# A change to a kernel

A Trainium2 kernel in raw Bass. Each change is traced through the code before it is run; then its result is given, and at the end why.

## The inputs

From the reference program:

~~~python
D_MODEL = 1024
BATCH = 1
SEQ = 1024
DEPTH = 2
DEC_BATCH = 8
DEC_SEQ = 16
PAST_LEN = 256
CHUNK = 64
HGRN_BLOCK = 16
N_AB = (DEPTH + 1) // 2
N_C = DEPTH // 2
H_A = 8
HD_A = 64
W_A = H_A * HD_A
LORA_W = 64
LORA_A = 64
LORA_G = 128
A_COLS = 3 * W_A + LORA_W + LORA_A + LORA_G
A_SPLITS = (W_A, 2 * W_A, 3 * W_A, 3 * W_A + LORA_W, 3 * W_A + LORA_W + LORA_A)
LNX_EPS = 64e-5
H_B = 16
HD_B = 64
W_B = H_B * HD_B
G_B = 2
N_B = 128
CONV_W = 4
XBC = W_B + 2 * G_B * N_B
B_COLS = W_B + XBC + H_B
IN_AB = A_COLS + B_COLS
MIX_AB = W_A + W_B
H_C = 8
DK_C = 128
DV_C = 128
W_C = H_C * DK_C
IN_C = 4 * W_C
D_FF = -(-8 * D_MODEL // (3 * 256)) * 256
kernel_name = 'rwkv7_mamba2_hgrn2_streaming_encoder_step'
~~~

The reference program's inputs, by name, type and shape:

~~~text
x_prompt: float32 [1, 1024, 1024]
x_sample: float32 [8, 16, 1024]
state_rwkv: float32 [8, 1, 8, 64, 64]
state_rwkv_shift: float32 [8, 1, 1792]
state_ssm: float32 [8, 1, 16, 64, 128]
state_conv: float32 [8, 1, 3, 1536]
state_hgrn: float32 [8, 1, 8, 128, 128]
c_prompt: float32 [1, 1024]
c_sample: float32 [8, 1024]
norm_mix_w: float32 [2, 1024]
norm_ffn_w: float32 [2, 1024]
norm_out_w: float32 [1024]
ada_w: float32 [2, 1024, 6144]
ada_b: float32 [2, 6144]
w_in_ab: float32 [1, 1024, 4368]
w_out_ab: float32 [1, 1536, 1024]
mu_a: float32 [1, 1792]
w0: float32 [1, 512]
w2: float32 [1, 64, 512]
a0: float32 [1, 512]
a2: float32 [1, 64, 512]
g2: float32 [1, 128, 512]
k_k: float32 [1, 512]
k_a: float32 [1, 512]
r_k: float32 [1, 8, 64]
lnx_w: float32 [1, 512]
lnx_b: float32 [1, 512]
conv_w: float32 [1, 4, 1536]
conv_b: float32 [1, 1536]
dt_bias: float32 [1, 16]
a_log: float32 [1, 16]
d_skip: float32 [1, 16]
norm_b_w: float32 [1, 1024]
w_in_c: float32 [1, 1024, 4096]
w_out_c: float32 [1, 1024, 1024]
lb_param: float32 [1, 1024]
norm_c_w: float32 [1, 1024]
w_gate: float32 [2, 1024, 2816]
w_up: float32 [2, 1024, 2816]
w_down: float32 [2, 2816, 1024]
~~~

## The kernel

This version passes the check below. Parts that the changes do not touch are left out, as marked.

~~~python
import math
from contextlib import ExitStack, contextmanager
import concourse.bass as bass
from concourse import mybir
F32 = mybir.dt.float32
F32R = mybir.dt.float32r
ACT = mybir.ActivationFunctionType
ALU = mybir.AluOpType
ds = bass.ds
P = 128
D = 1024
KD = D // P
TP = 1024
NS, LS = 8, 16
T = TP + NS * LS
# ... lines 16 to 18 left out
CH = 384
# ... lines 20 to 24 left out
FF = 2816
KF = FF // P
KACT = 12
# ... lines 28 to 52 left out
def bc(ap, axis, n):
    ap = ap.unsqueeze(axis)
    shape = list(ap.shape)
    shape[axis] = n
    return ap.to_broadcast(shape)
class Phase:
# ... lines 59 to 70 left out
    def sems(self, names):
        new = [self.nc.alloc_semaphore(f"{self.name}_{n}") for n in names.split()]
        self.own_sems += new
        return new
# ... lines 75 to 267 left out
        ins = nc.tensor.matmul(out[32 * u:32 * u + SEQS, :], g.scT[:, k, :], w[:, u * GW:(u + 1) * GW],
                               start=(k == 0), stop=(k == KD - 1))
# ... lines 270 to 280 left out
class Later:
    RING = 2
# ... lines 283 to 346 left out
class Norm:
    def __init__(self, nc, g, ph, ring, layer, which, sq, tail=True, room=None):
        self.nc, self.g, self.ring, self.sq, self.tail = nc, g, ring, sq, tail
        self.sc, self.sh = g.scale[:, layer, which, :, :], g.modcol(layer, 3 * which)
# ... lines 351 to 357 left out
    def sums(self, pe, chunks):
        for c in chunks:
# ... lines 360 to 363 left out
            parts = (self.g.sumsq, self.sq) if self.tail else (self.g.sumsq,)
# ... lines 365 to 368 left out
    def first_tiles(self, pe):
        ring, g = self.ring, self.g
        lo, hi = range(KD // 2), range(KD // 2, KD)
        def columns(chunks, k):
            pe.wait_ge(self.ready, k + 1)
        def products(u, ks, chunks, before=None):
# ... lines 375 to 433 left out
        for out, c0, c1, lo, hi, shape in pieces:
# ... lines 435 to 446 left out
class Ring:
    def __init__(self, nc, g, ph, kt):
        self.nc = nc
        self.raw, self.first_in, self.first = g.raw, g.first_in, 16 * g.firsts
# ... lines 451 to 454 left out
        self.raw_in, self.hi_half, self.split, self.mult, self.used = (names[i:i + 2] for i in range(0, 10, 2))
        self.held, self.half_split = names[10], names[11:]
    def load(self, sp, s, u, kt, src, at, cols=P):
# ... lines 458 to 465 left out
    def first_half_high(self, act, kt):
        lo = slice(0, kt // 2)
        act.wait_ge(self.first_in, self.first)
        self.nc.scalar.copy(self.wH[:, 0, lo], self.raw[:, 0, lo]).then_inc(self.half_split[0], 1)
    def first_half_low(self, dve, kt):
        lo = slice(0, kt // 2)
# ... lines 472 to 474 left out
    def split_step(self, pool, s, u, kt, cols=P, by_half=False, others=False):
        nc = self.nc
        raw, wH, wL = (t[:, u, 0:kt, 0:cols] for t in (self.raw, self.wH, self.wL))
# ... lines 478 to 485 left out
        if by_half:
            lo, hi = slice(0, kt // 2), slice(kt // 2, kt)
# ... lines 488 to 500 left out
    def multiply(self, pe, s, u, kt, xH, xL, before=None, rows=P, wide=False, by_half=False, ks=None):
# ... lines 502 to 508 left out
        def parts(chunks, k):
# ... lines 510 to 513 left out
        ins = self.products(u, kt, ks, range(NCH), xH, xL, parts, rows, wide)
        if ks[-1] == kt - 1:
            ins.then_inc(self.mult[u], 1)
    def products(self, u, kt, ks, chunks, xH, xL, before=None, rows=P, wide=False):
# ... lines 518 to 546 left out
def project_gates(nc, g, weights):
    n_steps = NC_ // 2
    with Phase(nc, "in_c") as ph:
        ring = Ring(nc, g, ph, KD)
        acc, mult, used = ring.acc, ring.mult, ring.used
# ... lines 552 to 570 left out
        def _(pool):
# ... lines 572 to 588 left out
            for i, m in enumerate(LEVELS):
                v = sums[:, 2 + i, :].rearrange("p (m u c) -> p m u c", u=2, c=m)
                lo, hi, nb = v[:, :, 0, :], v[:, :, 1, :], P // (2 * m)
# ... lines 592 to 651 left out
        def _(dve):
            stt = nc.vector.scalar_tensor_tensor
            norm.vector(dve)
            for n in range(NC_):
                u, h = n % 2, n % HC
                if n in FORGET:
# ... lines 658 to 666 left out
                    stt(log[:, u, :], raw_f[:, :], 0.0, log[:, u, :], ALU.min, ALU.subtract).then_inc(log_done, 1)
# ... lines 668 to 676 left out
def project_mixers(nc, g, A):
# ... lines 678 to 680 left out
    with Phase(nc, "in_ab") as ph:
        ring = Ring(nc, g, ph, KD)
        acc, mult, used = ring.acc, ring.mult, ring.used
# ... lines 684 to 687 left out
        (stored0, stored1, zeroed, whole, copied, mixed_, taken, shifted, tap, conv_done, silu_done, gate_done) = ph.sems(
# ... lines 689 to 696 left out
        small_in, = ph.sems("small_in")
# ... lines 698 to 729 left out
        def _(act):
# ... lines 731 to 764 left out
            for n in range(NAB):
# ... lines 766 to 768 left out
                if n in GATE:
                    if waiting is not None:
# ... lines 771 to 778 left out
                if waiting is not None:
# ... lines 780 to 858 left out
class GatedAdd:
    def __init__(self, nc, g, ph, ring, gate, sq):
        self.nc, self.g, self.ring, self.gate, self.sq = nc, g, ring, gate, sq
        self.tmp = ph.sb("tmp", [P, 2, NS * LS])
        self.added, self.sq_done, self.sum_done = ph.sems("added sq_done sum_done")
    def vector(self, dve, s, u, first, before, last):
# ... lines 865 to 868 left out
        for lo, hi, part, m in ((0, two, acc[:, u, 0:2, 0:CH], CH),
                                (two, TP, acc[:, u, 2:3, 0:TP - two], TP - two)):
# ... lines 871 to 877 left out
        nc.vector.tensor_tensor(self.tmp[:, u, :].rearrange("p (s t) -> p s t", t=LS),
                                acc[:, u, 2, TP - two:CH].rearrange("p (s t) -> p s t", t=LS),
                                gs, ALU.mult).then_inc(self.ring.used[u], 1)
        dve.wait_ge(self.ring.used[u], s + 1)
# ... lines 882 to 891 left out
def mixer_out(nc, g, weights, parts, gate, name, following):
    kt = max(parts)
    with Phase(nc, name) as ph:
# ... lines 895 to 898 left out
        hi_done, lo_done = ph.sems("hi_done lo_done")
# ... lines 900 to 905 left out
        def _(sp):
# ... lines 907 to 912 left out
            sp.wait_ge(ring.split[0], half * len(parts))
# ... lines 914 to 940 left out
        def _(dve):
            for k0, n, first in table:
                for k in range(n):
                    dve.wait_ge(hi_done, k0 + k + 1)
                    nc.vector.tensor_tensor(aL[:, k, :], g.act[:, k0 + k, :], aH[:, k, :].bitcast(F32),
                                            ALU.subtract).then_inc(lo_done, 1)
                if first == 0:
                    nc.vector.memset(g.sumsq[:, :], 0.0)
                last = first == table[-1][2]
# ... lines 950 to 958 left out
HALF = KD // 2
SLOTS = 4
B11, B21, T1, T2, B22, T3, T4, FAR_0, FAR_1 = range(9)
BX, BY, BZ, BV, BFAR1, BFAR2, BSUM = range(7)
class Mixed:
    def __init__(self, nc, g, ph, layer, which, halves, out1, out2, room, room2, tail=True):
        self.nc, self.g, self.N, self.out, self.tail, self.sq = nc, g, len(halves), (out1, out2), tail, room2[:, 0:T]
        self.first_in, self.first = g.first_in, 16 * g.firsts
        self.BH, self.BL = (ph.sb(n, [P, 7, HALF, CH], F32R) for n in ("BH", "BL"))
        self.hH, self.hL = (ph.sb(n, [P, KD, CH + SHIFTS + 2], F32R) for n in ("hH", "hL"))
        self.WH, self.WL = (ph.sb(n, [P, SLOTS, HALF, P], F32R) for n in ("WH", "WL"))
        self.S = ph.sb("S", [P, 2, HALF, P])
        self.diffs = [r.rearrange("p (k c) -> p k c", c=CH) for r in (room, room2)]
# ... lines 972 to 975 left out
        self.sc, self.sh = g.scale[:, layer, which, :, :], g.modcol(layer, 3 * which)
        self.halves = halves
        self.A11, self.A12, self.A21, self.A22 = (
            [g.raw[:, n, k * HALF:k * HALF + h, :] for h in halves] for n in range(2) for k in range(2))
        (self.raw1_in, self.raw2_in, self.b_hi, self.t_hi, self.h_hi, self.b_lo, self.t_lo, self.h_lo, self.diff_half,
         self.diff_set, self.ms_step, self.samples_ready, self.sq_done, self.sums_mm, self.ln_done, self.rstd_done) = ph.sems(
            "raw1_in raw2_in b_hi t_hi h_hi b_lo t_lo h_lo diff_half "
            "diff_set ms_step samples_ready sq_done sums_mm ln_done rstd_done")
        self.a11_hi, self.a12_hi, self.s1_hi, self.s2_hi, self.s4_hi, self.a22_hi, self.s3_hi, self.a21_hi = ph.sems(
            "a11_hi a12_hi s1_hi s2_hi s4_hi a22_hi s3_hi a21_hi")
        self.a11_lo, self.a12_lo, self.s1_lo, self.s2_lo, self.s4_lo, self.a22_lo, self.s3_lo, self.a21_lo = ph.sems(
            "a11_lo a12_lo s1_lo s2_lo s4_lo a22_lo s3_lo a21_lo")
        self.s1_set, self.s2_set, self.s4_set, self.s3_set = ph.sems("s1_set s2_set s4_set s3_set")
        (self.p1_mm, self.p2_mm, self.p5_mm, self.p6_mm, self.p3_mm, self.p7_mm, self.p4_mm, self.far1b_mm, self.far1_mm,
         self.far2b_mm, self.far2_mm) = ph.sems("p1_mm p2_mm p5_mm p6_mm p3_mm p7_mm p4_mm far1b_mm far1_mm far2b_mm far2_mm")
        (self.p1_copied, self.u2_copied, self.u3_copied, self.c11_done, self.c12_half, self.c12_done, self.c22_done,
         self.c21_done, self.near1, self.near2, self.far1_out, self.far2_out, self.far1_added, self.far2_added) = ph.sems(
# ... lines 993 to 996 left out
            return
        sp.wait_ge(self.s3_set, j)
        self.load(sp, 0, j, src, self.raw1_in)
    def load2(self, sp, j, src):
        if j:
            sp.wait_ge(self.s3_set, j)
            sp.wait_ge(self.a21_lo, j)
        self.load(sp, 1, j, src, self.raw2_in)
    def load(self, sp, n, j, src, loaded):
        for k in range(2):
            sp.dma_start(self.g.raw[:, n, k * HALF:k * HALF + self.halves[j]], src(k)).then_inc(loaded, 16)
    def low(self, pool, slot, src, hi, n, lo):
        h = self.halves[n - 1]
        pool.wait_ge(hi, n)
        self.nc.gpsimd.tensor_tensor(self.WL[:, slot, 0:h], src, self.WH[:, slot, 0:h].bitcast(F32), ALU.subtract).then_inc(lo, 1)
    def sums(self, pool, j):
        tt, S, h = self.nc.gpsimd.tensor_tensor, self.S, self.halves[j]
# ... lines 1014 to 1016 left out
        tt(S[:, 0, 0:h], self.A21[j], self.A22[j], ALU.add).then_inc(self.s1_set, 1)
# ... lines 1018 to 1020 left out
        tt(S[:, 1, 0:h], S[:, 0, 0:h], self.A11[j], ALU.subtract).then_inc(self.s2_set, 1)
    def differences(self, pool, j):
        tt, S, h = self.nc.gpsimd.tensor_tensor, self.S, self.halves[j]
        pool.wait_ge(self.s2_lo, j + 1)
        tt(S[:, 1, 0:h], self.A12[j], S[:, 1, 0:h], ALU.subtract).then_inc(self.s4_set, 1)
        pool.wait_ge(self.s1_lo, j + 1)
        tt(S[:, 0, 0:h], self.A11[j], self.A21[j], ALU.subtract).then_inc(self.s3_set, 1)
    def samples_high(self, act):
        copy, at = self.nc.scalar.copy, CH - NS * LS
        act.wait_ge(self.ms_step, 1)
        copy(self.hH[:, :, at:CH], self.ms).then_inc(self.ms_step, 1)
        for a, n in ((CH, SEQS), (CH + SEQS, SHIFTS - SEQS)):
            copy(self.hH[:, :, a:a + n], self.sh[:, :, 0:n]).then_inc(self.ms_step, 1)
    def pool_first(self, pool):
        low, S = self.low, self.S
# ... lines 1036 to 1043 stand in the diff
        low(pool, 2, S[:, 0], self.s1_hi, 1, self.s1_lo)
        low(pool, 3, S[:, 1], self.s2_hi, 1, self.s2_lo)
        self.differences(pool, 0)
        low(pool, 2, S[:, 1], self.s4_hi, 1, self.s4_lo)
        low(pool, 1, S[:, 0], self.s3_hi, 1, self.s3_lo)
    def pool_group(self, pool, j):
        low, S, h = self.low, self.S, self.halves[j]
        pool.wait_ge(self.raw1_in, 32 * j)
        low(pool, 2, self.A11[j], self.a11_hi, j + 1, self.a11_lo)
        low(pool, 3, self.A12[j], self.a12_hi, j + 1, self.a12_lo)
        self.sums(pool, j)
        low(pool, 0, S[:, 0, 0:h], self.s1_hi, j + 1, self.s1_lo)
        low(pool, 1, S[:, 1, 0:h], self.s2_hi, j + 1, self.s2_lo)
        self.differences(pool, j)
# ... lines 1058 to 1064 stand in the diff
                before(k)
            for w, lows in ((self.WH, (0, 1)), (self.WL, (0,))):
                for low in lows:
                    ins = self.nc.tensor.matmul(self.acc[:, bank, 0:n], w[:, slot, k, :], x(low, k),
                                                start=start and k == 0 and w is self.WH and low == 0,
                                                stop=stop and k == h - 1 and w is self.WL, skip_group_check=True)
        return ins
    def mixed(self, slot, bank, which, **more):
        return self.product(slot, bank, lambda low, k: (self.BH, self.BL)[low][:, which, k, :], **more)
    def far(self, slot, bank, half, first, n=CH + SHIFTS, **more):
        return self.product(slot, bank, lambda low, k: (self.hH, self.hL)[low][:, half * HALF + k, 0:n],
                            start=first, stop=not first, n=n, **more)
    def token_sums(self, pe, c):
# ... lines 1078 to 1081 left out
        parts = (self.g.sumsq, self.sq) if self.tail else (self.g.sumsq,)
# ... lines 1083 to 1086 left out
    def pe_first(self, pe):
        mixed, far = self.mixed, self.far
        pe.wait_ge(self.a11_lo, 1)
        mixed(2, BX, B11, stop=False, before=lambda k: pe.wait_ge(self.b_lo, k + 1)).then_inc(self.p1_mm, 1)
        pe.wait_ge(self.a12_lo, 1)
        mixed(3, BY, B21, before=lambda k: pe.wait_ge(self.b_lo, HALF + k + 1)).then_inc(self.p2_mm, 1)
        pe.wait_ge(self.samples_ready, 1)
        far(2, BFAR1, 0, True, before=lambda k: pe.wait_ge(self.h_lo, k + 1)).then_inc(self.far1b_mm, 1)
        far(3, BFAR1, 1, False, before=lambda k: pe.wait_ge(self.h_lo, HALF + k + 1)).then_inc(self.far1_mm, 1)
        pe.wait_ge(self.a22_lo, 1)
        far(0, BFAR2, 1, True).then_inc(self.far2b_mm, 1)
        pe.wait_ge(self.a21_lo, 1)
        far(1, BFAR2, 0, False).then_inc(self.far2_mm, 1)
        self.token_sums(pe, 0)
        pe.wait_ge(self.s1_lo, 1)
        mixed(2, BZ, T1, before=lambda k: pe.wait_ge(self.t_lo, k // 2 + 1)).then_inc(self.p5_mm, 1)
# ... lines 1103 to 1106 left out
        mixed(3, BX, T2, start=False, stop=False, before=lambda k: pe.wait_ge(self.t_lo, 3 + k // 2)).then_inc(self.p6_mm, 1)
        pe.wait_ge(self.s4_lo, 1)
        mixed(2, BV, B22, before=lambda k: pe.wait_ge(self.b_lo, 2 * HALF + k + 1)).then_inc(self.p3_mm, 1)
        pe.wait_ge(self.c11_done, 1)
        mixed(0, BY, T4, before=lambda k: pe.wait_ge(self.t_lo, 5 + k // 2)).then_inc(self.p4_mm, 1)
        pe.wait_ge(self.s3_lo, 1)
        pe.wait_ge(self.u2_copied, 1)
        mixed(1, BX, T3, start=False, before=lambda k: pe.wait_ge(self.t_lo, 7 + k // 2)).then_inc(self.p7_mm, 1)
    def pe_group(self, pe, j, n=CH + SHIFTS, fresh=lambda name: None):
# ... lines 1116 to 1119 left out
        mixed(2, BX, B11, stop=False, h=h, before=fresh(B11)).then_inc(self.p1_mm, 1)
        pe.wait_ge(self.a12_lo, j + 1)
        pe.wait_ge(self.c21_done, j)
        mixed(3, BY, B21, h=h, before=fresh(B21)).then_inc(self.p2_mm, 1)
        pe.wait_ge(self.far1_out, j)
        far(3, BFAR1, 1, True, n=n, h=h, before=fresh(FAR_1)).then_inc(self.far1b_mm, 1)
        far(2, BFAR1, 0, False, n=n, h=h, before=fresh(FAR_0)).then_inc(self.far1_mm, 1)
        pe.wait_ge(self.s1_lo, j + 1)
        pe.wait_ge(self.c22_done, j)
        mixed(0, BZ, T1, h=h, before=fresh(T1)).then_inc(self.p5_mm, 1)
        pe.wait_ge(self.s2_lo, j + 1)
        pe.wait_ge(self.p1_copied, j + 1)
        mixed(1, BX, T2, start=False, stop=False, h=h, before=fresh(T2)).then_inc(self.p6_mm, 1)
        pe.wait_ge(self.s4_lo, j + 1)
        pe.wait_ge(self.c12_done, j)
        mixed(2, BV, B22, h=h, before=fresh(B22)).then_inc(self.p3_mm, 1)
        pe.wait_ge(self.a22_lo, j + 1)
        pe.wait_ge(self.far2_out, j)
        far(3, BFAR2, 1, True, n=n, h=h).then_inc(self.far2b_mm, 1)
        pe.wait_ge(self.s3_lo, j + 1)
        pe.wait_ge(self.u2_copied, j + 1)
        mixed(0, BX, T3, start=False, h=h, before=fresh(T3)).then_inc(self.p7_mm, 1)
        pe.wait_ge(self.c11_done, j + 1)
        mixed(3, BY, T4, h=h, before=fresh(T4)).then_inc(self.p4_mm, 1)
        pe.wait_ge(self.a21_lo, j + 1)
        far(1, BFAR2, 0, False, n=n, h=h).then_inc(self.far2_mm, 1)
    def high(self, slot, src, hi):
        self.nc.scalar.copy(self.WH[:, slot, 0:src.shape[1]], src).then_inc(hi, 1)
    def scaled(self, out, src, k, signal):
        self.nc.scalar.activation(out, src, ACT.Copy, scale=self.sc[:, k, 0:1]).then_inc(signal, 1)
# ... lines 1150 to 1157 left out
    def take_p1(self, act, j):
        act.wait_ge(self.p1_mm, j + 1)
        self.nc.scalar.copy(self.out[0][:, 0:CH], self.acc[:, BX, 0:CH]).then_inc(self.p1_copied, 1)
    def take_u2(self, act, j):
        act.wait_ge(self.p6_mm, j + 1)
        self.nc.scalar.copy(self.out[0][:, CH:2 * CH], self.acc[:, BX, 0:CH]).then_inc(self.u2_copied, 1)
    def take_u3(self, act, j):
        act.wait_ge(self.p7_mm, j + 1)
        self.nc.scalar.copy(self.out[1][:, 0:CH], self.acc[:, BX, 0:CH]).then_inc(self.u3_copied, 1)
    def act_first(self, act):
        nc, g, high, S = self.nc, self.g, self.high, self.S
# ... lines 1169 to 1174 stand in the diff
                                 bias=g.eps[:, 0:1], scale=1.0 / D).then_inc(self.ln_done, 1)
        act.wait_ge(self.first_in, self.first)
        high(2, self.A11[0], self.a11_hi)
        high(3, self.A12[0], self.a12_hi)
        self.direct(B11, 0, 0)
        self.direct(B21, 1, 0)
        self.samples_high(act)
        far_high(0)
        act.wait_ge(self.raw2_in, 32)
# ... lines 1184 to 1189 stand in the diff
            nc.scalar.activation(self.sq, g.xT[:, KD - 1, :], ACT.Square).then_inc(self.sq_done, 1)
        act.wait_ge(self.s1_set, 1)
        act.wait_ge(self.far1b_mm, 1)
        high(2, S[:, 0], self.s1_hi)
        self.of_difference(act, T1, 0)
# ... lines 1195 to 1198 left out
        log_sum(0)
        self.of_difference(act, T2, 1)
        act.wait_ge(self.p5_mm, 1)
# ... lines 1202 to 1210 stand in the diff
        act.wait_ge(self.far2_mm, 1)
        act.wait_ge(self.s3_set, 1)
        high(1, S[:, 0], self.s3_hi)
        self.act_ahead(act, 1)
        self.of_difference(act, T3, 3)
        log_sum(2)
        act.wait_ge(self.ln_done, NCH)
        nc.scalar.activation(self.rstd[:, :], self.rstd[:, :], ACT.Exp, scale=-0.5).then_inc(self.rstd_done, 1)
    def act_ahead(self, act, j):
        act.wait_ge(self.raw1_in, 32 * j)
        act.wait_ge(self.p3_mm, j)
        self.high(2, self.A11[j], self.a11_hi)
    def act_second(self, act, j):
# ... lines 1224 to 1230 stand in the diff
        high(0, S[:, 0, 0:h], self.s1_hi)
        act.wait_ge(self.far2_mm, j)
        act.wait_ge(self.s2_set, j + 1)
# ... lines 1234 to 1252 stand in the diff
            self.nc.vector.scalar_tensor_tensor(
                self.BL[:, which, k, :], self.g.xT[:, half * HALF + k, c * CH:(c + 1) * CH], self.sc[:, half * HALF + k, 0:1],
                self.BH[:, which, k, :].bitcast(F32), ALU.mult, ALU.subtract).then_inc(self.b_lo, 1)
    def low_of_difference(self, dve, which, n):
        for h in range(2):
            dve.wait_ge(self.t_hi, 2 * n + h + 1)
            self.nc.vector.tensor_tensor(
                self.BL[:, which, 2 * h:2 * h + 2, :], self.diffs[which == T3][:, 2 * h:2 * h + 2, :],
                self.BH[:, which, 2 * h:2 * h + 2, :].bitcast(F32), ALU.subtract).then_inc(self.t_lo, 1)
    def minus_diff(self, room, half, c):
# ... lines 1263 to 1267 left out
    def dve_first(self, dve):
        tt, ms, at = self.nc.vector.tensor_tensor, self.ms, CH - NS * LS
        diff, diff2 = self.diffs
        tt(ms.rearrange("p k (s t) -> p k s t", t=LS), self.g.xT[:, :, TP:T].rearrange("p k (s t) -> p k s t", t=LS),
           bc(self.sc[:, :, 1:SEQS], 3, LS), ALU.mult).then_inc(self.ms_step, 1)
# ... lines 1273 to 1279 left out
        for k in range(KD):
            dve.wait_ge(self.h_hi, k + 1)
            self.nc.vector.scalar_tensor_tensor(
                self.hL[:, k, 0:TP - 2 * CH], self.g.xT[:, k, 2 * CH:TP], self.sc[:, k, 0:1],
                self.hH[:, k, 0:TP - 2 * CH].bitcast(F32), ALU.mult, ALU.subtract).then_inc(self.h_lo, 1)
        dve.wait_ge(self.diff_half, 1)
# ... lines 1286 to 1291 left out
        self.low_of_difference(dve, T2, 1)
        dve.wait_ge(self.t_lo, 4)
        self.minus_diff(diff, 1, 0)
        dve.wait_ge(self.diff_half, 2)
        self.minus_diff(diff2, 1, 1)
        self.low_of_difference(dve, T4, 2)
        self.low_of_difference(dve, T3, 3)
        dve.wait_ge(self.rstd_done, 1)
    def add_c11(self, dve, j):
        v = self.out[0][:, 0:CH]
# ... lines 1302 to 1315 stand in the diff
        self.nc.vector.tensor_tensor(v, v, self.rstd[:, 0:2 * CH], ALU.mult).then_inc(self.near1, 1)
    def take2(self, dve, j):
        tt, out = self.nc.vector.tensor_tensor, self.out[1]
        dve.wait_ge(self.u3_copied, j + 1)
        tt(out[:, CH:2 * CH], out[:, 0:CH], self.acc[:, BZ, 0:CH], ALU.add).then_inc(self.c22_done, 1)
        dve.wait_ge(self.p4_mm, j + 1)
        tt(out[:, 0:CH], out[:, 0:CH], self.acc[:, BY, 0:CH], ALU.add).then_inc(self.c21_done, 1)
    def weigh2(self, dve, j):
        tt, v = self.nc.vector.tensor_tensor, self.out[1][:, 0:2 * CH]
        dve.wait_ge(self.c21_done, j + 1)
        tt(v, v, self.rstd[:, 0:2 * CH], ALU.mult).then_inc(self.near2, 1)
    def take_far(self, dve, j, n):
        tt, out, bank = self.nc.vector.tensor_tensor, self.out[n], (BFAR1, BFAR2)[n]
        out_done, bias = (self.far1_out, self.far2_out)[n], self.bias[:, n, :]
        dve.wait_ge((self.far1_mm, self.far2_mm)[n], j + 1)
        tt(out[:, 2 * CH:T], self.acc[:, bank, 0:CH], self.rstd[:, 2 * CH:T], ALU.mult)
        self.nc.vector.tensor_copy(bias, self.acc[:, bank, CH:CH + SHIFTS]).then_inc(out_done, 1)
        dve.wait_ge(out_done, j + 1)
        v = out[:, TP:T].rearrange("p (s t) -> p s t", t=LS)
# ... lines 1335 to 1341 stand in the diff
    first_q = [sum(parts[:p]) for p in range(len(parts))]
    PAIRS_OUT = KD // 2
    n_down = PAIRS_OUT * len(parts)
    halves = [HALF] * N + [parts[i // PAIRS_OUT] for i in range(n_down)]
    G = N + n_down
    part_of = lambda j: divmod(j - N, PAIRS_OUT)
    units_to = [0]
    for h in parts:
        for name in FRESH:
            units_to.append(units_to[-1] + h)
    first_unit = lambda p, name: units_to[p * len(FRESH) + FRESH.index(name)]
    with Phase(nc, f"ffn{layer}") as ph:
        gated, up_room = ph.sb("gated", [P, T]), ph.sb("up", [P, HALF * CH])
        up, extra, sq_room = up_room[:, 0:T], up_room[:, T:T + CH], ph.sb("sq", [P, HALF * CH])
        even = g.sumsq
# ... lines 1357 to 1379 stand in the diff
                w = A[name][layer].rearrange("(k p) n -> p k n", p=P)
                return lambda k: w[:, k * HALF:(k + 1) * HALF, j * P:(j + 1) * P]
            def down_weights(j, n):
                p, pair = part_of(j)
                rows = A["w_down"][layer][first_q[p] * 2 * P:(first_q[p] + parts[p]) * 2 * P,
                                          (2 * pair + n) * P:(2 * pair + n + 1) * P]
                return lambda k: rows.rearrange("(q k p) n -> k p q n", p=P, k=2)[k]
            def load1(j):
                if j < G:
                    m.load1(sp, j, up_weights("w_gate", j) if j < N else down_weights(j, 0))
# ... lines 1390 to 1392 left out
            def store(j):
                q, odd = divmod(j, 2)
                put = lambda name, src, signal: sp.dma_start(g.hidden[name, q], src).then_inc(signal, 16)
                if odd:
                    sp.wait_ge(hidden_done, j + 1)
                    put(B21, up[:, chunk(0)], odd_stored)
                    put(B22, up[:, chunk(1)], odd_stored)
                    put(FAR_1, up[:, chunk(2)], odd_stored)
                    sp.wait_ge(t_done, 4 * q + 4)
                    put(T3, even[:, chunk(1)], mixed_stored)
                    put(T2, extra, mixed_stored)
                    put(T4, even[:, chunk(0)], mixed_stored)
                else:
                    sp.wait_ge(hidden_done, j + 1)
                    put(B11, even[:, chunk(0)], even_stored)
# ... lines 1408 to 1445 stand in the diff
                load_first(g, sp, following)
        @block.gpsimd
        def _(pool):
            m.pool_first(pool)
            for j in range(1, G):
                m.pool_group(pool, j)
        @block.tensor
        def _(pe):
            def fresh_of(j):
# ... lines 1455 to 1457 left out
                def units(name):
                    return lambda k: pe.wait_ge(u_lo, first_unit(p, name) + k + 1)
# ... lines 1460 to 1466 left out
        def _(act):
# ... lines 1468 to 1472 left out
            def take_u3(j):
                if j > N:
# ... lines 1475 to 1479 left out
                m.take_u3(act, j)
            def free1(act, j):
                if j <= N:
# ... lines 1483 to 1519 stand in the diff
                    silu(0)
                elif j <= N:
                    silu(j - 1)
                    take_u3(j - 1)
                    m.act_second(act, j)
# ... lines 1525 to 1532 stand in the diff
            tt, stt = nc.vector.tensor_tensor, nc.vector.scalar_tensor_tensor
            def multiply(j):
                q, odd = divmod(j, 2)
# ... lines 1536 to 1545 left out
                if odd:
                    dve.wait_ge(even_stored, 48 * (q + 1))
                    tt(even[:, chunk(1)], up[:, chunk(1)], even[:, chunk(1)], ALU.subtract).then_inc(t_done, 1)
                    tt(extra, up[:, chunk(1)], extra, ALU.subtract).then_inc(t_done, 1)
                    dve.wait_ge(t_done, 4 * q + 3)
# ... lines 1551 to 1562 stand in the diff
                dve.wait_ge(done, j + 1)
                stt(g.xT[:, at, 0:two], m.out[n][:, 0:two], gate[:, at, 0:1], g.xT[:, at, 0:two], ALU.mult, ALU.add
                    ).then_inc(near, 1)
            def add_far(j, n):
                at, bank, i = 2 * part_of(j)[1] + n, (BFAR1, BFAR2)[n], 2 * (j - N) + n
                dve.wait_ge((m.far1_mm, m.far2_mm)[n], j + 1)
                stt(g.xT[:, at, two:TP], acc[:, bank, 0:TP - two], gate[:, at, 0:1], g.xT[:, at, two:TP], ALU.mult, ALU.add)
                if i >= 2:
                    dve.wait_ge(added, i - 1)
                else:
                    dve.wait_ge(hidden_done, N)
                tt(by_seq(tmp[:, n, :]), by_seq(acc[:, bank, TP - two:CH]), bc(gate[:, at, 1:SEQS], 2, LS), ALU.mult
                   ).then_inc((m.far1_out, m.far2_out)[n], 1)
                dve.wait_ge((m.far1_out, m.far2_out)[n], j + 1)
                tt(g.xT[:, at, TP:T], g.xT[:, at, TP:T], tmp[:, n, :], ALU.add).then_inc(added, 1)
            def square(j, n):
                at = 2 * part_of(j)[1] + n
                if part_of(j)[0] == len(parts) - 1 and at < KD - 1:
                    dve.wait_ge(added, 2 * (j - N) + n + 1)
# ... lines 1582 to 1584 left out
                    tt(sq, g.xT[:, at, :], g.xT[:, at, :], ALU.mult).then_inc(squared, 1)
# ... lines 1586 to 1588 left out
            m.take_far(dve, 0, 0)
            m.add_c12(dve, 0)
            m.take_far(dve, 0, 1)
            m.weigh1(dve, 0)
            m.take2(dve, 0)
            m.weigh2(dve, 0)
            multiply(0)
            for j in range(1, G):
# ... lines 1597 to 1623 stand in the diff
                    multiply(j)
                if j == N:
                    dve.wait_ge(mixed_stored, 48 * NQ)
                    nc.vector.memset(g.sumsq[:, :], 0.0)
                if j >= N:
# ... lines 1629 to 1631 left out
def write_y(nc, g, weight, y_prompt, y_sample):
    with Phase(nc, "out") as ph:
        RING, BANKS = 4, 3
# ... lines 1635 to 1640 left out
        w_in, sq_done, summed, ln_done, rstd_done, turned, scaled = ph.sems(
            "w_in sq_done summed ln_done rstd_done turned scaled")
        outs = ph.sems("out0 out1 out2 out3")
# ... lines 1644 to 1648 left out
        def _(act):
            nc.scalar.preload_act_table_set("natural_log_exp_and_others")
            nc.scalar.activation(sq[:, :], g.xT[:, KD - 1, :], ACT.Square).then_inc(sq_done, 1)
            act.wait_ge(summed, 1)
            nc.scalar.activation(rstd[:, :], ss[:, 0:NT], ACT.Ln, bias=g.eps[:, 0:1], scale=1.0 / D).then_inc(ln_done, 1)
            act.wait_ge(ln_done, 1)
            nc.scalar.activation(rstd[:, :], rstd[:, :], ACT.Exp, scale=-0.5).then_inc(rstd_done, 1)
# ... lines 1656 to 1673 left out
        def _(dve):
            dve.wait_ge(w_in, 16)
            dve.wait_ge(rstd_done, 1)
            for t in range(NT):
                dve.wait_ge(turned, t + 1)
                if t >= RING:
                    dve.wait_ge(outs[t % RING], 16 * (t // RING))
# ... lines 1681 to 1683 left out
        def _(sp):
            sp.dma_start(w_row[:, :], weight.rearrange("(o n) -> o n", o=1).to_broadcast([P, D])).then_inc(w_in, 16)
            for t in range(NT):
                sp.wait_ge(scaled, t + 1)
                sp.dma_start(yp[t] if t < NTP else ys, rows[:, t % RING, :]).then_inc(outs[t % RING], 16)
            for u in range(RING):
                sp.wait_ge(outs[u], 16 * ((NT + RING - 1 - u) // RING))
# ... lines 1691 to 1702 left out
    def wait(self, sem, n=1, k=None):
# ... lines 1704 to 1715 left out
PAIRS = HA // 2
SUB = 64
def rwkv_tiles(nc, g, A, S, S_samples):
    with Phase(nc, "rwkv") as ph:
        def arr(name):
            return ph.sb(name, [P, PAIRS, P])
        room = g.act[:, PAIRS:KACT, :].rearrange("p a b -> p (a b)")
        used = [0]
# ... lines 1724 to 1760 left out
        (loaded0, loaded1, weights_in, lora_in, lora_mm, sig_done, a_done,
         gl_done, kk_done, kk2_done, ss_mm, kk_max, kk_ln, kinv_done, kkn_done, c_done, cprev_done, exps_done, am1, am2,
         kmod_done, ba_done, rk1, rk_done, dec_done, ar_done, tilde_done, bonus_mm, bonus_done) = ph.sems(
# ... lines 1764 to 1766 left out
        (masks_done, gram_mm, A_mm, gram_k_mm, gram_out, A_out, gram_k_out, T0_done, S1_mm, S1_out, S2_mm, S2_out,
# ... lines 1768 to 1770 left out
         out_done, states_set, RT_mm, RT_out, e_done, gl_mm, rows_in, rows_mm, states_in) = ph.sems(
# ... lines 1772 to 1803 left out
        def _(act):
# ... lines 1805 to 1849 left out
            def exps(u):
# ... lines 1851 to 1853 left out
                nc.scalar.activation(kk2[:, :, :], kk2[:, :, :], ACT.Exp, scale=-0.5).then_inc(kinv_done, 1)
# ... lines 1855 to 1860 left out
                nc.scalar.activation(sig[:, :, :], sig[:, :, :], ACT.Exp, scale=-KAPPA).then_inc(exps_done, 1)
# ... lines 1862 to 1870 left out
            def norm(c):
# ... lines 1872 to 1875 left out
                nc.scalar.activation(sq[:, :, :], sq[:, :, :], ACT.Exp, scale=-0.5).then_inc(rs_done, 1)
# ... lines 1877 to 2166 left out
        def _(pe):
# ... lines 2168 to 2236 left out
            def square(t):
                for q in range(2):
                    N, A1 = gram_b[:, t % 2, q, :, 0, :], A_low[:, q, 0, :, :]
# ... lines 2240 to 2477 left out
def between(nc, g, A, rw_S, rw_S_samples, early, decays, rwkv_out, shift_out, conv_out):
# ... lines 2479 to 2614 left out
        S, S_samples = keep("mb_S", [P, 2, WB]), keep("mb_S_samples", [P, NS, WB])
# ... lines 2616 to 2629 left out
def mamba_tiles(nc, g, A, S, S_samples, decays, shared, xbc, first_x, states_in, ssm_out, following):
    with Phase(nc, "mamba") as ph:
# ... lines 2632 to 2764 left out
        def _(dve):
# ... lines 2766 to 2788 left out
            def weigh(u):
                dve.wait_ge(xT, u + 1)
                if u:
                    dve.wait_ge(intra_mm, u)
                    dve.wait_ge(xde_done, u)
                for i in range(2):
                    ins = tt(xd[:, heads(i), :], by_head(bank[:, 4 + i, :]), bc(decays.tok[:, 0, u, heads(i)], 2, HDB),
                             ALU.mult)
                ins.then_inc(xd_done, 1)
# ... lines 2798 to 3031 left out
HC = 8
# ... lines 3033 to 3036 left out
def hgrn(nc, g, A, out_p, out_s, following):
    with Phase(nc, "hgrn") as ph:
# ... lines 3039 to 3047 left out
        S = arr("S", 2)
        room = g.act[:, HC:KACT, :].rearrange("p a b -> p (a b)")
# ... lines 3050 to 3089 left out
        def halves(ap, m):
# ... lines 3091 to 3518 left out
    g.xT = sb("xT", [P, KD, T])
    g.sumsq = sb("sumsq", [P, T])
    g.raw = sb("raw", [P, 2, KD, P])
# ... lines 3522 to 3531 left out
    g.scale = sb("scale", [P, DEPTH, 2, KD, SEQS])
# ... lines 3533 to 3538 left out
    g.before = sb("before", [P, P])
    g.notafter = sb("notafter", [P, P])
    g.after = sb("after", [P, P])
# ... lines 3542 to 3549 left out
def build(nc, A, outs):
# ... lines 3551 to 3553 left out
    with ExitStack() as ctx:
        g.pT = nc.dram_tensor("pT", [5 * HC * P, HALO + T], F32).ap()
        g.hidden = nc.dram_tensor("hidden", [9, FF // P // 2, P, CH], F32).ap()
# ... lines 3557 to 3610 left out
~~~

## The check

Each version is built for the chip and then run in the instruction-level simulator with its race detector on. The run must end, and the outputs must be finite and agree with the reference within bounds. A version can fail by a data race, a semaphore race, a deadlock, NaN or inf, wrong values, a read of memory that it has not written, or a refusal by the build. The simulator fills memory that was never written with NaN and refuses most reads of bytes that still belong to an earlier tile.

## Change 1, to the kernel above

~~~diff
--- before.py
+++ after.py
@@ -1036,8 +1036,6 @@
         pool.wait_ge(self.first_in, self.first)
         low(pool, 2, self.A11[0], self.a11_hi, 1, self.a11_lo)
         low(pool, 3, self.A12[0], self.a12_hi, 1, self.a12_lo)
-        self.nc.gpsimd.tensor_tensor(self.diffs[0], self.g.xT[:, 0:HALF, 0:CH], bc(self.sc[:, 0:HALF, 0], 2, CH), ALU.mult
-                                     ).then_inc(self.diff_half, 1)
         low(pool, 0, self.A22[0], self.a22_hi, 1, self.a22_lo)
         low(pool, 1, self.A21[0], self.a21_hi, 1, self.a21_lo)
         self.sums(pool, 0)
@@ -1058,7 +1056,8 @@
         low(pool, 2, S[:, 1, 0:h], self.s4_hi, j + 1, self.s4_lo)
         low(pool, 3, self.A22[j], self.a22_hi, j + 1, self.a22_lo)
         low(pool, 0, S[:, 0, 0:h], self.s3_hi, j + 1, self.s3_lo)
-        low(pool, 1, self.A21[j], self.a21_hi, j + 1, self.a21_lo)
+        if h == HALF:
+            low(pool, 1, self.A21[j], self.a21_hi, j + 1, self.a21_lo)
     def product(self, slot, bank, x, start=True, stop=True, n=CH, before=None, h=HALF):
         for k in range(h):
             if before:
@@ -1169,6 +1168,11 @@
         def far_high(first):
             for k in range(first, first + HALF):
                 self.scaled(self.hH[:, k, 0:TP - 2 * CH], g.xT[:, k, 2 * CH:TP], k, self.h_hi)
+        def weigh(n, c):
+            for k in range(HALF):
+                ins = nc.scalar.activation(self.diffs[n][:, k, :], g.xT[:, k, c * CH:(c + 1) * CH], ACT.Copy,
+                                           scale=self.sc[:, k, 0:1])
+            ins.then_inc(self.diff_half, 1)
         def log_sum(c):
             act.wait_ge(self.sums_mm, c + 1)
             nc.scalar.activation(self.rstd[:, c * CH:(c + 1) * CH], self.acc[:, BSUM + c % 2, 0:CH], ACT.Ln,
@@ -1184,6 +1188,7 @@
         high(0, self.A22[0], self.a22_hi)
         high(1, self.A21[0], self.a21_hi)
         far_high(HALF)
+        weigh(0, 0)
         self.take_p1(act, 0)
         self.direct(B22, 1, 1)
         if self.tail:
@@ -1202,9 +1207,7 @@
         act.wait_ge(self.s4_set, 1)
         high(2, S[:, 1], self.s4_hi)
         act.wait_ge(self.sums_mm, NCH)
-        for k in range(HALF):
-            ins = nc.scalar.activation(self.diffs[1][:, k, :], g.xT[:, k, CH:2 * CH], ACT.Copy, scale=self.sc[:, k, 0:1])
-        ins.then_inc(self.diff_half, 1)
+        weigh(1, 1)
         self.take_u2(act, 0)
         self.of_difference(act, T4, 2)
         log_sum(1)
@@ -1224,7 +1227,7 @@
         act.wait_ge(self.p4_mm, j)
         act.wait_ge(self.far2b_mm, j)
         self.high(3, self.A12[j], self.a12_hi)
-    def act_group(self, act, j, free1, refill=lambda act, j, n: None):
+    def act_group(self, act, j, free1, refill=lambda j, n: None):
         high, S, h = self.high, self.S, self.halves[j]
         act.wait_ge(self.p7_mm, j)
         act.wait_ge(self.s1_set, j + 1)
@@ -1234,19 +1237,19 @@
         high(1, S[:, 1, 0:h], self.s2_hi)
         free1(act, j)
         self.take_p1(act, j)
-        refill(act, j, 0)
+        refill(j, 0)
         act.wait_ge(self.far1_mm, j + 1)
         act.wait_ge(self.s4_set, j + 1)
         high(2, S[:, 1, 0:h], self.s4_hi)
         act.wait_ge(self.p2_mm, j + 1)
         high(3, self.A22[j], self.a22_hi)
-        refill(act, j, 1)
+        refill(j, 1)
         act.wait_ge(self.p5_mm, j + 1)
         act.wait_ge(self.s3_set, j + 1)
         high(0, S[:, 0, 0:h], self.s3_hi)
         self.take_u2(act, j)
         high(1, self.A21[j], self.a21_hi)
-        refill(act, j, 2)
+        refill(j, 2)
     def low_direct(self, dve, which, half, c, n):
         for k in range(HALF):
             dve.wait_ge(self.b_hi, n * HALF + k + 1)
@@ -1302,14 +1305,21 @@
         dve.wait_ge(self.p2_mm, j + 1)
         dve.wait_ge(self.p1_copied, j + 1)
         self.nc.vector.tensor_tensor(v, v, self.acc[:, BY, 0:CH], ALU.add).then_inc(self.c11_done, 1)
-    def add_c12(self, dve, j):
+    def add_c12(self, dve, j, between=lambda: None):
         v, tt = self.out[0][:, CH:2 * CH], self.nc.vector.tensor_tensor
         dve.wait_ge(self.p5_mm, j + 1)
         dve.wait_ge(self.u2_copied, j + 1)
         tt(v, v, self.acc[:, BZ, 0:CH], ALU.add).then_inc(self.c12_half, 1)
+        between()
         dve.wait_ge(self.p3_mm, j + 1)
         dve.wait_ge(self.c12_half, j + 1)
         tt(v, v, self.acc[:, BV, 0:CH], ALU.add).then_inc(self.c12_done, 1)
+    def last_low(self, dve, j):
+        h = self.halves[j]
+        if h < HALF:
+            dve.wait_ge(self.a21_hi, j + 1)
+            self.nc.vector.tensor_tensor(self.WL[:, 1, 0:h], self.A21[j], self.WH[:, 1, 0:h].bitcast(F32), ALU.subtract
+                                         ).then_inc(self.a21_lo, 1)
     def weigh1(self, dve, j):
         v = self.out[0][:, 0:2 * CH]
         dve.wait_ge(self.c12_done, j + 1)
@@ -1335,7 +1345,6 @@
         tt(v, v, bc(bias[:, 1:SEQS], 2, LS), ALU.add).then_inc((self.far1_added, self.far2_added)[n], 1)
 FRESH = (B11, B21, T1, T2, FAR_1, FAR_0, B22, T3, T4)
 FAR_OF = {FAR_0: 0, FAR_1: 1}
-RING = 4
 def ffn(nc, g, A, layer, following=None):
     N, NQ = KF, KF // 2
     parts = (4, 4, 3)
@@ -1357,23 +1366,24 @@
         m = Mixed(nc, g, ph, layer, 1, halves, gated[:, :], up, up_room[:, :], sq_room[:, :])
         acc, bias, raw = m.acc, m.bias, g.raw
         tmp, sq = gated[:, 2 * CH:2 * CH + 2 * NS * LS].rearrange("p (n c) -> p n c", n=2), m.rstd[:, :]
-        unit_room = sq_room[:, :].rearrange("p (k c) -> p k c", c=CH)
         gate = g.modcol(layer, 5)
         (silu_done, multiplied, hidden_done, even_stored, odd_stored, mixed_stored, t_done, u_hi, u_lo, tmp_set, added, squared,
          sum_done, cleared) = ph.sems(
             "silu_done multiplied hidden_done even_stored odd_stored mixed_stored t_done u_hi u_lo tmp_set added squared "
             "sum_done cleared")
-        u_in = ph.sems(" ".join(f"u_in{i}" for i in range(RING)))
+        u_in = ph.sems(" ".join(f"u_in{name}" for name in FRESH))
+        last_use = {B11: m.p1_mm, B21: m.p2_mm, T1: m.p5_mm, T2: m.p6_mm, FAR_1: m.far2b_mm, FAR_0: m.far2_mm,
+                    B22: m.p3_mm, T3: m.p7_mm, T4: m.p4_mm}
         block = ph.block()
         by_seq = lambda ap: ap.rearrange("p (s t) -> p s t", t=LS)
         chunk = lambda c: slice(c * CH, (c + 1) * CH)
         two = 2 * CH
         before_part = lambda j: (j + 1 - N) // PAIRS_OUT if j + 1 >= N and (j + 1 - N) % PAIRS_OUT == 0 and j + 1 < G else None
-        def rooms_of(name, i):
+        def rooms_of(name, h):
             if name in FAR_OF:
-                k = FAR_OF[name] * HALF + i
-                return m.hH[:, k, 0:CH], m.hL[:, k, 0:CH]
-            return m.BH[:, name, i, :], m.BL[:, name, i, :]
+                k = FAR_OF[name] * HALF
+                return m.hH[:, k:k + h, 0:CH], m.hL[:, k:k + h, 0:CH]
+            return m.BH[:, name, 0:h, :], m.BL[:, name, 0:h, :]
         @block.sync
         def _(sp):
             def up_weights(name, j):
@@ -1408,38 +1418,36 @@
                     put(FAR_0, even[:, chunk(2)], even_stored)
                     sp.wait_ge(t_done, 4 * q + 1)
                     put(T1, extra, even_stored)
-            def load_units(p, name):
-                if name == FRESH[0]:
+            def load_block(p, name):
+                if name == B11:
                     qs = first_q[p] + parts[p]
                     sp.wait_ge(m.t_lo, 8)
                     sp.wait_ge(even_stored, 48 * qs)
                     sp.wait_ge(odd_stored, 48 * qs)
                     sp.wait_ge(mixed_stored, 48 * qs)
-                for i in range(parts[p]):
-                    u = first_unit(p, name) + i
-                    if u >= RING:
-                        sp.wait_ge(u_lo, u - RING + 1)
-                    sp.dma_start(unit_room[:, u % RING, :], g.hidden[name, first_q[p] + i]).then_inc(u_in[u % RING], 16)
+                sp.wait_ge(last_use[name], N + p * PAIRS_OUT)
+                h = parts[p]
+                sp.dma_start(rooms_of(name, h)[1].bitcast(F32), g.hidden[name, first_q[p]:first_q[p] + h].rearrange("q p c -> p q c")
+                             ).then_inc(u_in[FRESH.index(name)], 16)
             load2(0)
             for j in range(G):
                 p = before_part(j)
                 if p is not None:
-                    load_units(p, B11)
-                    load_units(p, B21)
+                    load_block(p, B11)
+                    load_block(p, B21)
                 load1(j + 1)
                 if p is not None:
-                    load_units(p, T1)
-                    load_units(p, T2)
-                    load_units(p, FAR_1)
+                    load_block(p, T1)
+                    load_block(p, T2)
+                    load_block(p, B22)
+                    load_block(p, FAR_1)
+                    load_block(p, T3)
                 load2(j + 1)
                 if p is not None:
-                    load_units(p, FAR_0)
-                    load_units(p, B22)
+                    load_block(p, T4)
+                    load_block(p, FAR_0)
                 if j < N:
                     store(j)
-                if p is not None:
-                    load_units(p, T3)
-                    load_units(p, T4)
             if following is not None:
                 sp.wait_ge(m.s3_set, G)
                 sp.wait_ge(m.a21_lo, G)
@@ -1483,37 +1491,33 @@
                     act.wait_ge(hidden_done, j)
                 else:
                     act.wait_ge(m.near1, j)
-            def take_units(p, name, used, n):
-                act.wait_ge(used, n)
-                for i in range(parts[p]):
-                    u = first_unit(p, name) + i
-                    act.wait_ge(u_in[u % RING], 16 * (u // RING + 1))
-                    nc.scalar.copy(rooms_of(name, i)[0], unit_room[:, u % RING, :]).then_inc(u_hi, 1)
-            def refill(act, j, place):
-                p = before_part(j)
-                if p is not None and place == 0:
-                    take_units(p, B11, m.p1_mm, j + 1)
+            def round_block(p, name):
+                h = parts[p]
+                hi, room = rooms_of(name, h)
+                act.wait_ge(u_in[FRESH.index(name)], 16 * (p + 1))
+                for i in range(h):
+                    nc.scalar.copy(hi[:, i, :], room[:, i, :].bitcast(F32)).then_inc(u_hi, 1)
+            def refill(j, place):
+                p, last = before_part(j), before_part(j - 1)
+                if last is not None and place == 0:
+                    round_block(last, FAR_0)
+                    round_block(last, B22)
+                if last is not None and place == 1:
+                    round_block(last, T3)
+                if last is not None and place == 2:
+                    round_block(last, T4)
                 if p is not None and place == 1:
-                    take_units(p, B21, m.p2_mm, j + 1)
+                    round_block(p, B11)
                 if p is not None and place == 2:
-                    take_units(p, T1, m.p5_mm, j + 1)
-                    take_units(p, T2, m.p6_mm, j + 1)
-                    take_units(p, FAR_1, m.far2b_mm, j + 1)
-            def refill_rest(j):
-                p = before_part(j - 1)
-                if p is not None:
-                    take_units(p, FAR_0, m.far2_mm, j)
-                    take_units(p, B22, m.p3_mm, j)
-                    take_units(p, T3, m.p7_mm, j)
-            def refill_last(act, j, place):
-                p = before_part(j - 1)
-                if p is not None and place == 0:
-                    take_units(p, T4, m.p4_mm, j)
-                refill(act, j, place)
+                    round_block(p, B21)
             m.act_first(act)
             for j in range(1, G):
+                last = before_part(j - 1)
                 if j > 1:
                     m.act_ahead(act, j)
+                if last is not None:
+                    round_block(last, T1)
+                    round_block(last, T2)
                 if j == 1:
                     take_u3(0)
                     m.act_second(act, 1)
@@ -1525,8 +1529,9 @@
                 else:
                     take_u3(j - 1)
                     m.act_second(act, j)
-                refill_rest(j)
-                m.act_group(act, j, free1, refill_last)
+                if last is not None:
+                    round_block(last, FAR_1)
+                m.act_group(act, j, free1, refill)
             take_u3(G - 1)
         @block.vector
         def _(dve):
@@ -1551,12 +1556,12 @@
                     tt(even[:, chunk(0)], up[:, chunk(0)], extra, ALU.subtract).then_inc(t_done, 1)
                 else:
                     tt(extra, even[:, chunk(1)], even[:, chunk(0)], ALU.subtract).then_inc(t_done, 1)
-            def low_units(p, name):
-                for i in range(parts[p]):
-                    u = first_unit(p, name) + i
-                    hi, lo = rooms_of(name, i)
-                    dve.wait_ge(u_hi, u + 1)
-                    tt(lo, unit_room[:, u % RING, :], hi.bitcast(F32), ALU.subtract).then_inc(u_lo, 1)
+            def low_block(p, name):
+                h = parts[p]
+                hi, room = rooms_of(name, h)
+                for i in range(h):
+                    dve.wait_ge(u_hi, first_unit(p, name) + i + 1)
+                    tt(room[:, i, :], room[:, i, :].bitcast(F32), hi[:, i, :].bitcast(F32), ALU.subtract).then_inc(u_lo, 1)
             def add_near(j, n):
                 at = 2 * part_of(j)[1] + n
                 done, near = ((m.c12_done, m.near1), (m.c21_done, m.near2))[n]
@@ -1597,27 +1602,27 @@
                 p, last = before_part(j), before_part(j - 1)
                 if j < N:
                     dve.wait_ge(hidden_done, j)
-                if last is not None:
-                    low_units(last, FAR_0)
-                    low_units(last, B22)
-                    low_units(last, T3)
                 m.add_c11(dve, j)
                 if last is not None:
-                    low_units(last, T4)
+                    low_block(last, FAR_0)
+                m.take_far(dve, j, 0) if j < N else add_far(j, 0)
+                if last is not None:
+                    low_block(last, B22)
                 if p is not None:
-                    low_units(p, B11)
-                m.take_far(dve, j, 0) if j < N else add_far(j, 0)
+                    low_block(p, B11)
+                m.add_c12(dve, j, (lambda: low_block(last, T3)) if last is not None else (lambda: None))
+                m.last_low(dve, j)
+                if last is not None:
+                    low_block(last, T4)
                 if p is not None:
-                    low_units(p, B21)
-                m.add_c12(dve, j)
-                if p is not None:
-                    low_units(p, T1)
+                    low_block(p, B21)
+                    low_block(p, T1)
                 m.weigh1(dve, j) if j < N else add_near(j, 0)
                 if p is not None:
-                    low_units(p, T2)
+                    low_block(p, T2)
                 m.take2(dve, j)
                 if p is not None:
-                    low_units(p, FAR_1)
+                    low_block(p, FAR_1)
                 m.weigh2(dve, j) if j < N else add_near(j, 1)
                 m.take_far(dve, j, 1) if j < N else add_far(j, 1)
                 if j < N:
~~~

### Trace

1. The diff, hunk by hunk.
- `pool_first`: the gpsimd product into `diffs[0]` with its `diff_half` increment is removed.
- `pool_group`: `low(pool, 1, A21[j], ...)` runs only if `h == HALF`.
- `act_first`: a helper `weigh(n, c)` now fills `diffs[0]` and `diffs[1]` on ScalarE and increments `diff_half`.
- `act_group`: `refill` loses its `act` argument.
- `add_c12` gains `between`. A new `last_low` on VectorE writes `WL[:, 1, 0:h]`, reads `A21[j]` and increments `a21_lo`.
- `ffn`: `unit_room` and the global `RING` go. There are nine `u_in` semaphores, a `last_use` table and block-sized `rooms_of`.
- Sync: `load_block` DMAs hidden blocks straight into `BL`/`hL`.
- ScalarE: `round_block` in new places. VectorE: `low_block`, in place, in a new order.

2. Constants. N = 22, parts (4, 4, 3), PAIRS_OUT = 4, n_down = 12, G = 34. `before_part(j)` is 0 at j = 21, 1 at 25, 2 at 29. `halves` is 4 for j = 0..29 and 3 for j = 30..33.

3. Is `diffs[0]` still written before it is read? `weigh(0, 0)` increments `diff_half` to 1 on its last activation, and ScalarE's queue is strict FIFO. `dve_first` has `dve.wait_ge(self.diff_half, 1)` and later 2 for `weigh(1, 1)`. Both increments now come from one engine, in order. The `of_difference` lines are only partly printed, but the value and shape [P, 4, 384] are unchanged. Closed by those waits.

4. Block DMA shapes. For p = 0, name B11: destination `BL[:, 0, 0:4, :]` is [128, 4, 384]; source `g.hidden[0, 0:4]` rearranged to "p q c" is [128, 4, 384], float32 both sides through `bitcast(F32)`, so no cast on the sync queue. For FAR_1, `hL[:, 4:8, 0:384]` matches. Part 2 takes 8:11. The last dimension is contiguous.

5. Does a block DMA overwrite a `BL` room still being multiplied? Part 0 waits `last_use[name] >= 22`, part 1 26, part 2 30. Group 21 makes the 22nd increment. The table: FAR_1 is read by half 1, last in `far2b_mm`; FAR_0 by half 0, last in `far2_mm`; T1 `p5_mm`, T2 `p6_mm`, B22 `p3_mm`, T3 `p7_mm`, T4 `p4_mm`. These match `pe_group`. `BH`/`hH` are rewritten by ScalarE after `u_in`, which follows the same waits. No overlap found.

6. Order of `u_hi`. `first_unit` follows FRESH = B11, B21, T1, T2, FAR_1, FAR_0, B22, T3, T4. ScalarE rounds B11 (place 1) and B21 (place 2) in group j; then T1, T2, FAR_1, FAR_0, B22, T3, T4 in j+1. VectorE runs B11, B21, T1, T2, FAR_1 in j, then FAR_0, B22, T3, T4. Counts agree: for p = 0, B11 ends at 4, B21 at 8, T1 at 12, FAR_0 at 24, T4 at 36. The in-place subtraction reads and writes the same elements after ScalarE's read, by `dve.wait_ge(u_hi, ...)`.

7. Can it deadlock at j = 21 and 22? VectorE waits for T1 after `add_c12(21)`. ScalarE reaches T1 after `act_ahead(22)`, needing `raw1_in` and `p3_mm` 22, neither behind VectorE's T1. `silu(21)` sits behind `weigh1(21)`, which needs only T1's low; T2 is rounded before `silu(21)`. FAR_1 is rounded after `act_second(22)`, which wants `p4_mm` and `far2b_mm` 22, both of group 21. Sync's FAR_0 wait is `far2_mm` 22, then `store(21)`; nothing in group 21 needs that store. In j = 22, FAR_0 is rounded at place 0 before ScalarE waits `far1_mm` 23; B22's low precedes `add_c12`, which waits `p3_mm`; T3's low in `between` follows `u2_copied`, and T3 was rounded at place 1, before `take_u2`. T4 follows `p3_mm`. No cycle shows.

8. `last_low`: is `WL` slot 1 free? At j = 30 VectorE waits `a21_hi` 31. ScalarE issues that high after `take_u2`, which waits `p6_mm` 31, the last reader of slot 1's s2 values. The write is ordered. Is `a21_lo` a semaphore race across engines? Gpsimd makes increments 1..30; VectorE's 31st follows `a21_hi` 31, behind ScalarE's `act.wait_ge(self.far2_mm, j)` with j = 30, and tensor waited `a21_lo` 30 before that product. Ordered.

9. What else did gpsimd's `a21_lo` stand for? `load2(j)` has only
`sp.wait_ge(self.s3_set, j)` and `sp.wait_ge(self.a21_lo, j)`
before its DMAs rewrite `raw[:, 1, 0:h]` (A21) and `raw[:, 1, 4:4+h]` (A22). Readers of A22[j] are ScalarE's `high(3, self.A22[j], ...)`, gpsimd's `sums`, and gpsimd's `low(pool, 3, self.A22[j], self.a22_hi, j + 1, self.a22_lo)`. In `pool_group` that low stands after `differences`, thus after `s3_set`, and before the old `low(pool, 1, A21...)`. For j <= 29, a gpsimd `a21_lo` comes after the A22 low on the same engine's queue. From j = 30 it comes from VectorE.

10. Is the gap closed otherwise? Take j = 30, `load2(31)`. Sync holds `s3_set` 31, which gpsimd raises before `low(2, S1)` and `low(3, A22)`. It holds `a21_lo` 31 from VectorE, which has passed `p3_mm` 31 in `add_c12` and `a21_hi` 31. Tensor's order is `p3_mm`, then `pe.wait_ge(self.a22_lo, j + 1)`, so `p3_mm` 31 carries `s4_lo` 31 but not `a22_lo` 31. ScalarE before `a21_hi` 31 has waited `p5_mm`, `p6_mm`, `s3_set`; it raises `a22_hi` itself but never waits `a22_lo`. The T3 low in `between` adds only `u_hi`. `load1(31)` waits `s3_set` 31; `before_part(30)` is None, so no `load_block` wait helps.

11. So the A22 part of `load2(31)`, into `raw[:, 1, 4:7, :]`, has no wait that follows gpsimd's read of `A22[30]`. On the clock the low would probably end during p3's nine matmuls, but nothing enforces it. The same holds for `load2(32)` and `load2(33)`. The three lines of the local `load2` wrapper are not printed; the printed `Mixed.load2` holds the waits.

12. Weighing. Shapes, `u_hi` counts and slot reuse hold, and no deadlock was found. The one fault is the lost order between gpsimd's A22 read and the sync DMA from j = 30, an unordered read and write of SBUF that a race detector should report whatever the timing. Forecast: a data race on `g.raw`.

Verdict before the run: it fails with a data race (chance of passing: 12 in 100).

### Result

The version failed with a data race.

~~~text
RaceCondition: Single-core race (core 0)
WRITE(raw) without proper synchronization with prior op READ(raw) which is Pool instruction #630, but this WRITE is only synchronized with Pool instructions through #629. The current op is SDMA packets on HWDGE queue of SP (qSPDynamicHW) engines 0,1,2,3,4,5,6,7,8,9,10,11,12,13,14,15 (#414 on engine 0).
Prior Instruction I-14812 :  PL TensorTensor wait:S[ffn0_a22_hi]>=31 out=[dt.float32r@ffn0_WL_set+1536:[[2048, 128], [1, 384]]] in=[dt.float32@raw_set+1536:[[2048, 128], [1, 384]], dt.float32@ffn0_WH_set+1536:[[2048, 128], [1, 384]]] op=AluOpType.subtract  update:S[ffn0_a22_lo]++1
Current Instruction I-13962 :  SP DMACopy out=[dt.float32@raw_set+1536:[[2048, 128], [128, 3], [1, 128]]] in=[dt.float32@in_w_down_set+2228608:[[1024, 128], [262144, 3], [1, 128]]] queue=qSPDynamicHW mode=Copy oob_is_err=True cce_op=AluOpType.bypass single_packet=False ant_dge_precooked=True  update:S[ffn0_raw2_in]+=16
~~~

## Trying a fix

Steps 9 to 11 found it: Pool #630, waiting `a22_hi` 31, reads `raw+1536` (`A22[30]`), while `load2(31)` writes it under `raw2_in`. `load2` needs gpsimd's `a22_lo`; the `following` load gets the same wait as a precaution, since the body of `load_first`, which refills `raw` after `s3_set` G and `a21_lo` G, is left out.

~~~diff
--- before.py
+++ after.py
@@ -1001,4 +1001,5 @@
         if j:
             sp.wait_ge(self.s3_set, j)
+            sp.wait_ge(self.a22_lo, j)
             sp.wait_ge(self.a21_lo, j)
         self.load(sp, 1, j, src, self.raw2_in)
@@ -1451,4 +1452,5 @@
             if following is not None:
                 sp.wait_ge(m.s3_set, G)
+                sp.wait_ge(m.a22_lo, G)
                 sp.wait_ge(m.a21_lo, G)
                 load_first(g, sp, following)
~~~

`a22_lo` rises once per group, all on gpsimd, so from group 1 on counts j and G cover the last reads of A22 (in group 0 `sums` reads it after the low, and `s3_set` covers that), and later increments stay ordered. ScalarE issues `a22_hi` before `a21_hi` in each group from 1 on, so no new cycle appears. The main risk is a second fault in the reordered block rounding or in lines left out, which the first race could have hidden. Chance of passing: 84 in 100.

The patched version passed the check.

The run confirms that `a22_lo` orders the refill and that no second fault shows; the patched version was not run on a chip. The patch cures the fault and adds only this order: sync may wait for Pool's A22 low, as before the change, so `last_low` on VectorE and the block loads stay. The `m.a22_lo` wait at `G` rests on the left-out body of `load_first`, as the try says, and no run tested it alone.

## Why change 1 failed

The rule, from the message and the code: a DMA that writes must wait for something that follows another engine's read of the old bytes. Before the change Pool raised `a21_lo` after its A22 low, so the one wait in `load2` covered that read too. The Trainium skill's architecture page calls unsynced concurrent access to the same memory a real hazard. On a chip a late Pool read would take `load2(31)`'s weights and spoil `WL`; not run, and timing may hide it.

The trace in hindsight. The forecast was right, by the real cause: steps 9 to 11 decided it, and they hold. Step 10's chain through `s4_lo` but not `a22_lo` fits the message's "#629".

Step 11 names `load2(31)`, (32) and (33); the patched version also guards the `load_first` after `sp.wait_ge(m.a21_lo, G)`. Its point about the unprinted local `load2` wrapper is settled: the message shows that no wait there orders the pair. The pass of the patched version agrees, in the simulator, with steps 3 to 8: block rooms, `u_hi` counts, the handover of `a21_lo` to VectorE, and no deadlock.

To carry over. When a semaphore's increment moves to another engine, list every wait on it and check which earlier reads and writes on the old engine's queue that wait also covered, here a DMA refill of a buffer that the old engine still reads.
